# A change to a kernel

A Trainium2 kernel in Tile for eight cores. Each change is traced through the code before it is run; then its result is given, and at the end why.

## The inputs

From the reference program:

~~~python
D_MODEL = 1024
BATCH = 1
SEQ = 512
DEPTH = 2
N_MIXERS = 2
EPS = 1e-6
BLOCK = 128
SWA_HEADS = 16
SWA_KV_HEADS = 2
SWA_HEAD_DIM = 64
WINDOW = 128
SWA_GROUP = SWA_HEADS // SWA_KV_HEADS
SWA_QKV_DIM = (SWA_HEADS + 2 * SWA_KV_HEADS) * SWA_HEAD_DIM
DIFF_HEADS = 8
DIFF_HEAD_DIM = 64
DIFF_QKV_DIM = 3 * DIFF_HEADS * 2 * DIFF_HEAD_DIM
D_FF = 2816
CONV_WIDTH = 3
N_A_LAYERS = (DEPTH + 1) // 2
N_B_LAYERS = DEPTH // 2
kernel_name = "hybrid_swa_sink_diffattn_alibi_convffn"
_drawn_inputs = setup_float32
def setup_float32(seed: int = 0) -> dict:
    key = jax.random.key(0)
    ks = jax.random.split(key, 24)
    f32 = jnp.float32
    def nrm(k, shape, scale):
        return jax.random.normal(k, shape, f32) * scale
    def gain(k, shape):
        return 1.0 + 0.02 * jax.random.normal(k, shape, f32)
    return {
        "x": jax.random.normal(ks[0], (BATCH, SEQ, D_MODEL), f32),
        "mix_pre_g": gain(ks[1], (DEPTH, D_MODEL)),
        "mix_post_g": gain(ks[2], (DEPTH, D_MODEL)),
        "ffn_pre_g": gain(ks[3], (DEPTH, D_MODEL)),
        "ffn_post_g": gain(ks[4], (DEPTH, D_MODEL)),
        "swa_w_qkv": nrm(ks[5], (N_A_LAYERS, D_MODEL, SWA_QKV_DIM), D_MODEL ** -0.5),
        "swa_sinks": nrm(ks[6], (N_A_LAYERS, SWA_HEADS), 1.0),
        "swa_w_o": nrm(ks[7], (N_A_LAYERS, SWA_HEADS * SWA_HEAD_DIM, D_MODEL),
                        (SWA_HEADS * SWA_HEAD_DIM) ** -0.5),
        "diff_w_qkv": nrm(ks[8], (N_B_LAYERS, D_MODEL, DIFF_QKV_DIM), D_MODEL ** -0.5),
        "diff_lam_q1": nrm(ks[9], (N_B_LAYERS, DIFF_HEAD_DIM), 0.1),
        "diff_lam_k1": nrm(ks[10], (N_B_LAYERS, DIFF_HEAD_DIM), 0.1),
        "diff_lam_q2": nrm(ks[11], (N_B_LAYERS, DIFF_HEAD_DIM), 0.1),
        "diff_lam_k2": nrm(ks[12], (N_B_LAYERS, DIFF_HEAD_DIM), 0.1),
        "diff_subln_g": gain(ks[13], (N_B_LAYERS, 2 * DIFF_HEAD_DIM)),
        "diff_w_o": nrm(ks[14], (N_B_LAYERS, DIFF_HEADS * 2 * DIFF_HEAD_DIM, D_MODEL),
                         (DIFF_HEADS * 2 * DIFF_HEAD_DIM) ** -0.5),
        "ffn_w_up": nrm(ks[15], (DEPTH, D_MODEL, 2 * D_FF), D_MODEL ** -0.5),
        "ffn_conv_w": nrm(ks[16], (DEPTH, CONV_WIDTH, 2 * D_FF), CONV_WIDTH ** -0.5),
        "ffn_conv_b": nrm(ks[17], (DEPTH, 2 * D_FF), 0.01),
        "ffn_w_down": nrm(ks[18], (DEPTH, D_FF, D_MODEL), D_FF ** -0.5),
    }
def setup_float32(seed=0):
    import zlib
    import numpy as np
    out = dict(_drawn_inputs(seed))
    spreads = {}
    factors = {'ffn_post_g': 3.284,
     'diff_lam_q1': 20.456,
     'diff_lam_k1': 49.253,
     'diff_subln_g': 40.024,
     'ffn_conv_b': 4.377,
     'diff_lam_q2': 8.0,
     'diff_lam_k2': 8.0}
    for name, (base, spread) in spreads.items():
        noise = np.random.default_rng([zlib.crc32(name.encode()), seed]).standard_normal(out[name].shape)
        drawn = base * np.exp(spread * noise) if base else spread * noise
        out[name] = __import__('jax').numpy.asarray(drawn.astype(out[name].dtype))
    for name, factor in factors.items():
        out[name] = (out[name] * factor).astype(out[name].dtype)
    return out
def setup_inputs():
    return {k: jnp.asarray(v).astype(jnp.bfloat16) for k, v in setup_float32(0).items()}
~~~

## The kernel

This version passes the check below. Parts that the changes do not touch are left out, as marked.

~~~python
import math
from concourse import bass, mybir
BF = mybir.dt.bfloat16
F32 = mybir.dt.float32
ALU = mybir.AluOpType
ACTF = mybir.ActivationFunctionType
GROUPS = [list(range(8))]
P = 128
KT = 8
EPS = 1e-6
LN_EXP = "natural_log_exp_and_others"
GELU = "gelu_apprx_tanh_and_others"
ARS = "abs_reciprocal_sqrt_and_small"
NEG = -1e30
CH = [(0, 128), (128, 128), (256, 96)]
def input_shard_spec():
    axes = ("core_a", "core_b", "hbm")
    return {
        "swa_sinks": (None, axes),
        "ffn_w_down": (None, axes, None),
    }
class Sched:
    def __init__(self, warm):
        self.ops, self.warm = [], warm
    def add(self, cost, fn, deps=(), at=0.0, alloc=(), free=()):
        self.ops.append((cost, fn))
        return len(self.ops) - 1
    def run(self, plan, pe):
        assert sorted(p[0] for p in plan) == list(range(len(self.ops)))
        for n, e, s in plan:
            cost, fn = self.ops[n]
            if e == "PE":
                k = int((s - pe - 0.1) / 0.27)
                if k > 0:
                    self.warm(k)
                pe = s + cost[e]
            fn(e)
# ... lines 38 to 61 left out
def kernel(tc, ins, outs):
    nc = tc.nc
    lam_init = 0.8 - 0.6 * math.exp(-0.3)
    def order(after, before):
        tc.add_manual_dep(
            after.ins,
            before.ins.name,
            mybir.DependencyInfo(mybir.DependencyClass.Sync, mybir.DependencyReason.DATA),
            reason="order",
        )
    def act_set(name):
        nc.scalar.preload_act_table_set(name)
# ... lines 74 to 82 left out
    ):
        wz = cp.tile([P, 512], BF, name="wz")
        nc.vector.memset(wz[:], 0.0)
        wps = wmp.tile([P, 512], F32, name="wps")
        def warm(n, cols=512):
            for _ in range(n):
                nc.tensor.matmul(wps[:, 0:cols], lhsT=wz[:, 0:P], rhs=wz[:, 0:cols], start=True, stop=True)
        def psum(dtype=F32, cols=512):
            return pp.tile([P, cols], dtype, tag="ps", name="ps")
        x = ins["x"]
        wqkv0 = ins["swa_w_qkv"][0].rearrange("(k p) c -> p k c", p=P)
        wkv = wp.tile([P, KT, 256], BF, name="wkv")
        wqr = wp.tile([P, KT, P], BF, name="wqr")
        xT = [wp.tile([P, KT, P], BF, name=f"xT{t}") for t in range(4)]
        gr = cp.tile([P, P], BF, name="gr")
        sk = cp.tile([P, 2], BF, name="sk")
        def load_xT(t):
            nc.sync.dma_start_transpose(out=xT[t][:], in_=x[0, t * P:(t + 1) * P, :])
# ... lines 101 to 110 left out
        xof = wp.tile([P, 512], BF, name="xof")
        def load_own():
            for j in range(2):
                nc.sync.dma_start(out=xof[64 * j:64 * j + 64, :],
                                  in_=x[0, bass.ds(pid * 64, 64), 512 * j:512 * j + 512])
            nc.sync.dma_start(out=gr[16:32, :], in_=ins["ffn_pre_g"].rearrange("l (k p) -> (l k) p", p=P))
            nc.sync.dma_start(out=gr[32:33, :], in_=ins["diff_subln_g"][:, :])
        def load_wo(name):
            t = wp.tile([P, KT, 1024], BF, name=name + "_t", tag="wo", bufs=1)
            src = ins[name][0].rearrange("(k p) c -> p k c", p=P)
            r = []
            for k in range(0, KT, 2):
                r.append(nc.sync.dma_start(out=t[:, k:k + 2, :], in_=src[:, k:k + 2, :]))
            return t, r
        def load_ffn(l):
            up = wp.tile([P, KT, 2, 352], BF, name=f"up{l}")
            src = ins["ffn_w_up"][l].rearrange("(k p) (h f) -> p k h f", p=P, h=2)
            r = []
            for k in range(0, KT, 2):
                for h in range(2):
                    r.append(nc.sync.dma_start(out=up[:, k:k + 2, h, :], in_=src[:, k:k + 2, h, bass.ds(pid * 352, 352)]))
            return up, r
        def load_dn(l):
            r = []
            dn = wp.tile([P, 3, 1024], BF, name=f"dn{l}")
            dsrc = ins["ffn_w_down"][l]
            r.append(nc.sync.dma_start(
                out=dn[:, 0:2, :], in_=dsrc[0:256, :].rearrange("(k p) c -> p k c", p=P)))
            r.append(nc.sync.dma_start(out=dn[0:96, 2, :], in_=dsrc[256:352, :]))
            return dn, r
        gpost2 = {n: cp.tile([P, 2, 512], BF, name=n) for n in ("mix_post_g", "ffn_post_g")}
        gpost = {(n, l): t[:, l, :] for n, t in gpost2.items() for l in range(2)}
        lamt = cp.tile([P, 4, 64], BF, name="lamt")
        cw = cp.tile([P, 704], BF, name="cw")
        cwv = cw[:].rearrange("p (h f) -> p h f", h=2)
        def small_loads():
# ... lines 147 to 154 left out
            for n, t in gpost2.items():
                for j in range(2):
                    nc.sync.dma_start(out=t[64 * j:64 * j + 64],
                                      in_=ins[n][:, j * 512:(j + 1) * 512].unsqueeze(0).broadcast_to([64, 2, 512]))
            for j, n in enumerate(["diff_lam_q1", "diff_lam_k1", "diff_lam_q2", "diff_lam_k2"]):
                nc.sync.dma_start(out=lamt[:, j, :], in_=ins[n][0:1, :].broadcast_to([P, 64]))
        vpid = nc.vector.partition_id()
        ones = cp.tile([P, P], F32, name="ones")
        nc.vector.memset(ones[:], 1.0)
        identf = cp.tile([P, P], F32, name="identf")
        nc.gpsimd.affine_select(out=identf[:], in_=ones[:], compare_op=ALU.is_equal, fill=0.0, base=0,
                                pattern=[[-1, P]], channel_multiplier=1)
        gd = [cp.tile([P, P], F32, name=f"gd{t}") for t in range(4)]
        for t in range(4):
            nc.gpsimd.memset(gd[t][:], 0.0)
        dist = cp.tile([P, 512], F32, name="dist")
        nc.gpsimd.iota(dist[:], pattern=[[-1, 512]], base=384, channel_multiplier=1,
                       allow_small_or_imprecise_dtypes=True)
        epst = cp.tile([P, 1], F32, name="epst")
        nc.vector.memset(epst[:], EPS)
        epso = cp.tile([P, 1], F32, name="epso")
        nc.vector.memset(epso[:], EPS * 2.0 ** -60)
        ident = cp.tile([P, P], BF, name="ident")
        nc.vector.tensor_copy(ident[:], identf[:])
        msk = cp.tile([P, P], F32, name="msk")
        gT = cp.tile([P, 40], F32, name="gT")
        warm(7)
        slt = cp.tile([P, 24], F32, name="slt")
        slo = cp.tile([P, 3], F32, name="slo")
        bsw = cp.tile([P, 2, 256], F32, name="bsw")
        bdf = cp.tile([P, 512], F32, name="bdf")
        wk = wp.tile([P, KT, 64], BF, name="wk")
        wv = wp.tile([P, KT, 64], BF, name="wv")
        wq0 = wp.tile([P, KT, P], BF, name="wq0")
        vkv = (vpid // 4) * 64
        sn0 = [[cp.tile([P, 257], F32, name=f"sn{h}{b}") for b in range(4)] for h in range(2)]
        negsk = cp.tile([P, 2], F32, name="negsk")
        def bias_consts():
# ... lines 193 to 198 left out
            for h in range(2):
                nc.vector.tensor_scalar(out=bsw[:, h, :], in0=dist[:, 256:512], scalar1=slo[:, h:h + 1], scalar2=None,
                                        op0=ALU.mult)
                nc.gpsimd.affine_select(out=bsw[:, h, :], in_=bsw[:, h, :], compare_op=ALU.is_ge, fill=NEG, base=128,
# ... lines 203 to 205 left out
        def sink_consts():
            nc.vector.tensor_scalar(out=negsk[:], in0=sk[:], scalar1=-1.0, scalar2=None, op0=ALU.mult)
            for h in range(2):
                for b in range(4):
                    nc.vector.tensor_copy(sn0[h][b][:, 256:257], negsk[:, h:h + 1])
        def late_bias():
            nc.vector.tensor_scalar(out=bdf[:], in0=dist[:], scalar1=slo[:, 2:3], scalar2=None, op0=ALU.mult)
            nc.gpsimd.affine_select(out=bdf[:], in_=bdf[:], compare_op=ALU.is_ge, fill=NEG, base=384,
                                    pattern=[[-1, 512]], channel_multiplier=1)
            for o, i in ((slice(0, 64), slice(64, 128)), (slice(64, 128), slice(0, 64))):
                nc.vector.tensor_scalar(out=msk[o, i], in0=identf[o, o], scalar1=1.0 / 1024, scalar2=None, op0=ALU.mult)
            nc.vector.tensor_scalar(out=msk[0:64, 0:64], in0=identf[0:64, 0:64], scalar1=1.0 / 1024, scalar2=None,
                                    op0=ALU.mult)
            nc.vector.tensor_scalar(out=msk[64:128, 64:128], in0=identf[64:128, 64:128], scalar1=1.0 / 1024,
                                    scalar2=None, op0=ALU.mult)
        def rstd_of(sps):
            rr = sp.tile([P, 2], F32, name="rr")
            act(rr[:, 1:2], sps[:, 0:1], ACTF.Abs_reciprocal_sqrt, bias=epst[:])
            return rr[:, 1:2]
        H0, H1 = slice(0, 256), slice(256, 512)
        class Post:
            def __init__(self, res, resb, g, pieces, full=True):
                self.res, self.resb, self.g, self.n, self.full = res, resb, g, pieces, full
                self.mg = sp.tile([P, 512], BF, name="mg")
                self.sm = [sp.tile([P, 1], F32, name=f"sm{a}") for a in range(pieces)]
                self.sx = sp.tile([P, 2 * pieces], F32, name="sx")
                self.pm = psum()
                if full:
                    self.px = psum()
            def gain(self, ps, s):
                nc.vector.tensor_tensor(out=self.mg[:, s], in0=ps, in1=self.g[:, s], op=ALU.mult)
            def sq_m(self, a, ps):
                j = sp.tile([P, 256], BF, name="sqs", bufs=2)
                act(j[:, 0:ps.shape[-1]], ps, ACTF.Square, accum_out=self.sm[a][:])
            def dots(self, a, s):
                for i, (v, f) in enumerate(((self.resb, 2.0), (self.mg, 1.0))):
                    j = sp.tile([P, 256], BF, name="sqx", bufs=2)
                    o = 2 * a + i
                    nc.vector.tensor_tensor_reduce(out=j[:, 0:s.stop - s.start], in0=self.mg[:, s], in1=v[:, s],
                                                   scale=f, scalar=0.0 if a == 0 else self.sx[:, o - 2:o - 1],
                                                   op0=ALU.mult, op1=ALU.add, accum_out=self.sx[:, o:o + 1])
            def sum_m(self, a):
                nc.tensor.matmul(self.pm[:, 0:1], lhsT=msk[:], rhs=self.sm[a][:], start=(a == 0),
                                 stop=(a == self.n - 1))
            def sum_x(self):
                nc.tensor.matmul(self.px[:, 0:2], lhsT=msk[:], rhs=self.sx[:, 2 * self.n - 2:2 * self.n], start=True,
                                 stop=True)
            def scales(self, xe):
                self.rs = rstd_of(self.pm)
                t = sp.tile([P, 4], F32, name="tsum")
                nc.vector.tensor_copy(t[:, 0:1], self.px[:, 0:1])
                act(t[:, 1:2], self.px[:, 1:2], ACTF.Identity, scale=self.rs, bias=t[:, 0:1])
                act(t[:, 2:3], t[:, 1:2], ACTF.Abs_reciprocal_sqrt, scale=self.rs, bias=xe)
                self.rs2 = t[:, 2:3]
                self.dgr = sp.tile([P, P], F32, name="dgr", bufs=1)
                nc.vector.tensor_scalar(out=self.dgr[:], in0=identf[:], scalar1=self.rs, scalar2=None, op0=ALU.mult)
                self.t, self.xe0 = t, xe
            def next_xe(self):
                xe = sp.tile([P, 1], F32, name="xe")
                nc.vector.scalar_tensor_tensor(out=xe[:], in0=self.t[:, 1:2], scalar=self.rs, in1=self.xe0,
                                               op0=ALU.mult, op1=ALU.add)
                self.xe = xe
        def full_res(mg, rs, res):
            xf = sp.tile([P, 512], F32, name="xf")
            nc.vector.scalar_tensor_tensor(out=xf[:], in0=mg[:], scalar=rs, in1=res[:], op0=ALU.mult, op1=ALU.add)
            return xf
        def pre_gather(po, gcol, name, table, w1=0):
            dg1 = sp.tile([P, P], BF, name="dg1")
            nc.vector.tensor_scalar(out=dg1[:], in0=ident[:], scalar1=po.rs2, scalar2=None, op0=ALU.mult)
            dg2 = sp.tile([P, P], BF, name="dg2")
            act(dg2[:], po.dgr[:], ACTF.Copy, scale=po.rs2)
            warm(w1)
            dst = [wp.tile([P, 8, P], BF, name=f"{name}{a}", tag=f"hall{a}", bufs=2) for a in range(4)]
            with tc.collective(replica_groups=GROUPS, shared_outs=[d[:] for d in dst], sems=4) as cc:
                incs = []
                for a in range(4):
                    hp = psum()
                    blk = slice(a * P, a * P + P)
                    nc.tensor.matmul(hp[:, 0:P], lhsT=po.resb[:, blk], rhs=dg1[:], start=True, stop=False)
                    nc.tensor.matmul(hp[:, 0:P], lhsT=po.mg[:, blk], rhs=dg2[:], start=False, stop=True)
                    h = sp.tile([P, P], BF, name=f"hs{a}")
                    gv = gT[:, gcol:gcol + 8].rearrange("p (j c) -> p c j", j=2)[:, a, :]
                    nc.vector.tensor_tensor(out=h[:].rearrange("p (j q) -> p j q", j=2),
                                            in0=hp[:, 0:P].rearrange("p (j q) -> p j q", j=2),
                                            in1=gv.unsqueeze(2).broadcast_to([P, 2, 64]), op=ALU.mult)
                    incs.append(cc.remote_dma_broadcast_einops(dst[a][:], h[:], remote_sem=cc.sems[a],
                                                               repeat="R p f -> S p R f"))
                act_set(table)
                warm(5)
                r = full_res(po.mg, po.rs, po.res)
                po.next_xe()
                rb = sp.tile([P, 512], BF, name="xfb")
                act(rb[:], r[:], ACTF.Copy)
                for a in range(4):
                    cc.wait_inc(cc.sems[a], incs[a], acquire=[dst[a][:]])
            views = [d[:].rearrange("p r (k f) -> p r k f", k=2) for d in dst]
            return [(lambda k=k: views[k // 2][:, :, k % 2, :]) for k in range(KT)], (r, rb)
        def kb(k):
            return (k % 2) * 4 + k // 2
        lsum = cp.tile([P, 4], F32, name="lsum")
        neglam = cp.tile([P, 1], F32, name="neglam")
        def late_consts():
            ljunk = cp.tile([P, 64], F32, name="ljunk")
            for j in range(2):
                nc.vector.tensor_tensor_reduce(out=ljunk[:], in0=lamt[:, 2 * j, :], in1=lamt[:, 2 * j + 1, :],
                                               scale=1.0, scalar=0.0, op0=ALU.mult, op1=ALU.add,
                                               accum_out=lsum[:, j:j + 1])
            act(lsum[:, 2:4], lsum[:, 0:2], ACTF.Exp)
            nc.vector.tensor_tensor(out=neglam[:], in0=lsum[:, 3:4], in1=lsum[:, 2:3], op=ALU.subtract)
            nc.vector.tensor_scalar(out=neglam[:], in0=neglam[:], scalar1=-lam_init, scalar2=None, op0=ALU.add)
        pbs, PTs, ptp = {}, {}, {}
        oT = wp.tile([P, 8, 64], BF, name="oT0")
        lsum0 = cp.tile([P, 8], F32, name="lsum0")
        negm0 = cp.tile([P, 8], F32, name="negm0")
        ri0 = cp.tile([P, 8], F32, name="ri0")
        bias_consts()
        gp = psum(BF, 1024)
        nc.tensor.transpose(gp[:, 0:16], gr[0:16, :], ident[0:16, 0:16])
        nc.vector.tensor_copy(gT[:, 0:16], gp[:, 0:16])
        vkva = (nc.scalar.partition_id() // 4) * 64
        warm(2)
        warm(1, 256)
        gTb = cp.tile([P, 8], BF, name="gTb")
        nc.vector.tensor_copy(gTb[:], gp[:, 0:8])
        sink_consts()
        kT = [wp.tile([P, P], BF, name=f"kT0{t}") for t in range(4)]
        qT = [wp.tile([P, P], BF, name=f"qT0{t}") for t in range(4)]
        v0 = [wp.tile([P, 64], BF, name=f"v0{t}") for t in range(4)]
        R = [cp.tile([P, P + 1], F32, name=f"R{t}") for t in range(4)]
        gs0, kqv = {}, {}
        def evac_copy(eng, out, in_, scale=None):
            if eng == "ACT":
                act(out, in_, ACTF.Copy, scale=1.0 if scale is None else scale)
            elif scale is None:
                nc.vector.tensor_copy(out, in_)
            else:
                nc.vector.tensor_scalar(out=out, in0=in_, scalar1=scale, scalar2=None, op0=ALU.mult)
        def w_gain(eng, dst, src, ks):
            n = dst.shape[-1]
            if eng == "DVE":
                nc.vector.tensor_tensor(out=dst[:, ks, :], in0=src["DVE"][:, ks, :],
                                        in1=gTb[:, ks].unsqueeze(2).broadcast_to([P, ks.stop - ks.start, n]),
                                        op=ALU.mult)
            else:
                for k in range(ks.start, ks.stop):
                    act(dst[:, k, :], src["ACT"][:, k, :], ACTF.Copy, scale=gT[:, k:k + 1])
        qps0, sps0, PTs = {}, {}, {}
        def gram(t):
            gs0[t] = psum()
            for k in range(KT):
                for e in range(2):
                    r = slice(64 * e, 64 * e + 64)
                    nc.tensor.matmul(gs0[t][r, 0:64], lhsT=xT[t][:, k, r], rhs=xT[t][:, k, r], start=(k == 0),
                                     stop=(k == KT - 1))
        def gdiag(t):
            for e in range(2):
                r = slice(64 * e, 64 * e + 64)
                nc.vector.tensor_tensor(out=gd[t][r, r], in0=gs0[t][r, 0:64], in1=identf[r, r], op=ALU.mult)
        def rsum(t):
            nc.tensor.matmul(gs0[t][:, 256:256 + P], lhsT=ones[:], rhs=gd[t][:], start=True, stop=True)
            nc.tensor.matmul(gs0[t][:, 256 + P:257 + P], lhsT=gd[t][:], rhs=ones[:, 0:1], start=True, stop=True)
        lnr = [cp.tile([P, P + 1], F32, name=f"lnr{t}") for t in range(4)]
        def k_mm(t):
            kqv[t] = psum()
            for k in range(KT):
                for e in range(2):
                    nc.tensor.matmul(kqv[t][64 * e:64 * e + 64, 0:P], lhsT=wk[:, k, :], rhs=xT[t][:, k, :],
                                     start=(k == 0), stop=(k == KT - 1))
        def v_mm0(t):
            vps0[t] = psum()
            for k in range(KT):
                nc.tensor.matmul(vps0[t][:, 0:64], lhsT=xT[t][:, k, :], rhs=wv[:, k, :], start=(k == 0),
                                 stop=(k == KT - 1))
        vps0 = {}
        def q_mm(t, ks):
            if ks[0] == 0:
                qps0[t] = psum()
            for k in ks:
                nc.tensor.matmul(qps0[t][:, 0:P], lhsT=wq0[:, k, :], rhs=xT[t][:, k, :], start=(k == 0),
                                 stop=(k == KT - 1))
        def evac_k(t):
            nc.vector.tensor_tensor(out=kT[t][:], in0=kqv[t][:, 0:P], in1=R[t][:, 0:P], op=ALU.mult)
        def evac_q(t):
            nc.vector.scalar_tensor_tensor(out=qT[t][:], in0=qps0[t][:, 0:P], scalar=0.125, in1=R[t][:, 0:P],
                                           op0=ALU.mult, op1=ALU.mult)
        def stage_s(b):
            ks = [0] if b == 0 else [b - 1, b]
            for h in range(2):
                ps = sps0[b, h] = psum()
                for j, kt in enumerate(ks):
                    nc.tensor.matmul(ps[:, j * P:j * P + P], lhsT=qT[b][64 * h:64 * h + 64, :],
                                     rhs=kT[kt][64 * h:64 * h + 64, :], start=True, stop=True)
        def stage_m(b, h):
            o = 128 if b == 0 else 0
            c = 2 * b + h
            nc.vector.tensor_tensor_reduce(out=sn0[h][b][:, o:256], in0=sps0[b, h][:, 0:256 - o],
                                           in1=bsw[:, h, o:256], scale=-1.0, scalar=negsk[:, h:h + 1],
                                           op0=ALU.add, op1=ALU.min, accum_out=negm0[:, c:c + 1])
        def stage_x(b, h):
            o = 128 if b == 0 else 0
            c = 2 * b + h
            pb = pbs[b, h] = wp.tile([P, 257], BF, name=f"pb{b}{h}")
            act(pb[:, o:257], sn0[h][b][:, o:257], ACTF.Exp, scale=-1.0, bias=negm0[:, c:c + 1],
                accum_out=lsum0[:, c:c + 1])
        dgd0 = {}
        PT0 = [wp.tile([P, 4, 256], BF, name=f"PT0{h}", tag=f"fs{h}", bufs=1) for h in range(2)]
        dg0 = wp.tile([P, 8, P], BF, name="dg0", tag="fs2", bufs=1)
        def stage_d(b, h, eng):
            c = 2 * b + h
            dg = dgd0[b, h] = dg0[:, 2 * b + h, :]
            evac_copy(eng, dg, ident[:], ri0[:, c:c + 1])
        def stage_p(b, h):
            nj = 1 if b == 0 else 2
            o = 256 - nj * P
            pt = ptp[b, h] = psum()
            for j in range(nj):
                nc.tensor.matmul(pt[:, j * P:(j + 1) * P], lhsT=pbs[b, h][:, o + j * P:o + (j + 1) * P],
                                 rhs=dgd0[b, h], start=True, stop=True)
        def stage_e(b, h, eng):
            w = P if b == 0 else 256
            PTs[b, h] = PT0[h][:, b, :]
            evac_copy(eng, PTs[b, h][:, 0:w], ptp[b, h][:, 0:w])
        opv = {}
        def stage_c(b):
            ks = [0] if b == 0 else [b - 1, b]
            opv[b] = psum()
            for h in range(2):
                for j, kt in enumerate(ks):
                    nc.tensor.matmul(opv[b][64 * h:64 * h + 64, 0:P], lhsT=v0[kt][:],
                                     rhs=PTs[b, h][:, j * P:(j + 1) * P],
                                     start=(j == 0), stop=(j == len(ks) - 1))
        S = Sched(warm)
        at_x = [13.4, 14.4, 17.0, 18.0]
        at_w = 16.1
        wkg = S.add({"DVE": 0.6}, lambda e: w_gain(e, wk, {"DVE": wkv[:, :, bass.ds(vkv, 64)]}, slice(0, 8)))
        wvs = {"ACT": wkv[:, :, bass.ds(vkva + 128, 64)], "DVE": wkv[:, :, bass.ds(vkv + 128, 64)]}
        wvg = [S.add({"DVE": 0.33, "ACT": 0.96}, lambda e, i=i: w_gain(e, wv, wvs, slice(4 * i, 4 * i + 4)))
               for i in range(2)]
        wqg = [S.add({"DVE": 0.335, "ACT": 0.59}, lambda e, i=i: w_gain(e, wq0, {"ACT": wqr, "DVE": wqr},
                                                                        slice(2 * i, 2 * i + 2)), at=at_w)
               for i in range(4)]
        rop, kop, vop, qop = [], [], [], []
        for t in range(4):
            g = S.add({"PE": 0.3}, lambda e, t=t: gram(t), at=at_x[t], alloc=[("g", t)])
            d = S.add({"DVE": 0.27}, lambda e, t=t: gdiag(t), [g])
            r = S.add({"PE": 0.28}, lambda e, t=t: rsum(t), [d])
            l = S.add({"ACT": 0.25}, lambda e, t=t: act(lnr[t][:], gs0[t][:, 256:257 + P], ACTF.Ln, scale=1.0 / 1024,
                                                        bias=epst[:]), [r], free=[("g", t)])
            rr = S.add({"ACT": 0.2}, lambda e, t=t: act(R[t][:], lnr[t][:], ACTF.Exp, scale=-0.5), [l])
            k = S.add({"PE": 0.53}, lambda e, t=t: k_mm(t), [wkg], at=at_x[t], alloc=[("k", t)])
            kop.append(S.add({"DVE": 0.2}, lambda e, t=t: evac_k(t), [k, rr], free=[("k", t)]))
# ... lines 457 to 462 left out
        for b in range(4):
            i = 1 if b else 0
            ks = [kop[b]] + ([kop[b - 1]] if b else [])
            vs = [vop[b]] + ([vop[b - 1]] if b else [])
            sc = S.add({"PE": 0.2 if b else 0.1}, lambda e, b=b: stage_s(b), [qop[b]] + ks, alloc=[("s", b, 0), ("s", b, 1)])
            xs = []
            for h in range(2):
# ... lines 470 to 482 left out
        S.run(PLAN0, 13.4)
        warm(4)
        wo0, ld = load_wo("swa_w_o")
        load_own()
        small_loads()
        gatet = cp.tile([P, 2], F32, name="gatet")
        nc.gpsimd.tensor_copy(gatet[:], lsum0[:, 4:6])
        xe0 = cp.tile([P, 1], F32, name="xe0")
        xsq = cp.tile([P, 2], F32, name="xsq")
        for a, c in enumerate((H0, H1)):
            j = sp.tile([P, 256], BF, name="sqs", bufs=2)
            act(j[:], xof[:, c], ACTF.Square, accum_out=xsq[:, a:a + 1])
        act_set(ARS)
        def a2a(dst, src):
            with tc.collective(replica_groups=GROUPS, shared_outs=[dst[:]], sems=1) as cc:
                inc = cc.remote_dma_broadcast_einops(dst[:], src[:], remote_sem=cc.sems[0],
                                                     rearrange="R p S f -> S p R f")
                cc.wait_inc(cc.sems[0], inc, acquire=[dst[:]])
        oall0 = wp.tile([P, 8, 64], BF, name="oall0")
        a2a(oall0, oT)
        late_bias()
        gp = psum(BF, 1024)
        nc.tensor.transpose(gp[:, 0:33], gr[0:33, :], ident[0:33, 0:33])
        nc.vector.tensor_copy(gT[:, 16:33], gp[:, 16:33])
        sublng = cp.tile([P, 1], F32, name="sublng")
        nc.vector.tensor_scalar(out=sublng[:], in0=gT[:, 32:33], scalar1=1.0 - lam_init, scalar2=None, op0=ALU.mult)
        cp_ps = psum(BF, 1024)
        for h in range(2):
            for m, (o, n) in enumerate(CH):
                nc.tensor.transpose(cp_ps[0:n, (h * 3 + m) * 8:(h * 3 + m) * 8 + 8],
                                    cwv[0:8, h, o:o + n], ident[0:8, 0:8])
        cT = cp.tile([P, 6, 8], F32, name="cT")
        for h in range(2):
            nc.vector.tensor_copy(cT[:, h * 3:h * 3 + 2, :],
                                  cp_ps[:, h * 24:h * 24 + 16].rearrange("p (a b) -> p a b", a=2))
            nc.vector.tensor_copy(cT[0:96, h * 3 + 2, :], cp_ps[0:96, h * 24 + 16:h * 24 + 24])
        xsp = psum()
        for a in range(2):
            nc.tensor.matmul(xsp[:, 0:1], lhsT=msk[:], rhs=xsq[:, a:a + 1], start=(a == 0), stop=(a == 1))
        nc.vector.tensor_scalar(out=xe0[:], in0=xsp[:, 0:1], scalar1=EPS, scalar2=None, op0=ALU.add)
        warm(2)
        PIECES = [slice(0, 192), slice(192, 384), slice(384, 512)]
        def oproj(wo, src):
            pss = [psum() for _ in PIECES]
            first = None
            for ps, c in zip(pss, PIECES):
                n = c.stop - c.start
                for r in range(8):
                    for j in range(2):
                        m = nc.tensor.matmul(ps[64 * j:64 * j + 64, 0:n], lhsT=src[:, r, :],
                                             rhs=wo[:, r, j * 512 + c.start:j * 512 + c.stop], start=(r == 0),
                                             stop=(r == 7))
                        first = first or m
            return pss, first
        def ffn(l, h, up, dn, g, res):
            acts, first = [], []
            tiles = [(m, hf) for m in range(3) for hf in range(2)]
            ups = {}
            def up_mm(t, ks):
                m, hf = t
                o, n = CH[m]
                if t not in ups:
                    ups[t] = psum()
                for k in ks:
                    first.append(nc.tensor.matmul(ups[t][0:n, :], lhsT=up[:, kb(k), hf, o:o + n], rhs=h[k](),
                                                  start=(k == 0), stop=(k == KT - 1)))
            cs, gs = {}, {}
            def conv_i(t):
                m, hf = t
                n = CH[m][1]
                w = cT[0:n, hf * 3 + m, :]
                c = cs[t] = sp.tile([P, 512], BF, name=f"c{hf}")
                act(c[0:n, :], ups[t][0:n, :], ACTF.Identity, scale=w[:, 3 * l + 2:3 * l + 3], bias=w[:, 6 + l:7 + l])
            def conv_s(t):
                m, hf = t
                n = CH[m][1]
                u, c, w = ups[t], cs[t], cT[0:n, hf * 3 + m, :]
                nc.vector.scalar_tensor_tensor(out=c[0:n, 1:512], in0=u[0:n, 0:511], scalar=w[:, 3 * l + 1:3 * l + 2],
                                               in1=c[0:n, 1:512], op0=ALU.mult, op1=ALU.add)
                nc.vector.scalar_tensor_tensor(out=c[0:n, 2:512], in0=u[0:n, 0:510], scalar=w[:, 3 * l:3 * l + 1],
                                               in1=c[0:n, 2:512], op0=ALU.mult, op1=ALU.add)
            def gelu(m):
                n = CH[m][1]
                gs[m] = sp.tile([P, 512], BF, name="gl")
                act(gs[m][0:n, :], cs[m, 0][0:n, :], ACTF.Gelu_apprx_tanh)
            def mult(m):
                n = CH[m][1]
                a = wp.tile([P, 512], BF, name=f"act{m}_{l}", tag=f"act{m}", bufs=1)
                nc.vector.tensor_tensor(out=a[0:n, :], in0=gs[m][0:n, :], in1=cs[m, 1][0:n, :], op=ALU.mult)
                acts.append(a)
# ... lines 573 to 575 left out
            for t in tiles:
                up_mm(t, range(6, 8) if t in tiles[:2] else range(8))
                conv_i(t)
                conv_s(t)
# ... lines 580 to 584 left out
            fsend = [wp.tile([P, 8, P], BF, name=f"fs{l}{a}", tag=f"fs{a}", bufs=1) for a in range(4)]
            recv = [wp.tile([P, 8, P], BF, name=f"rv{l}{a}", tag=f"rv{a}", bufs=1) for a in range(4)]
            with tc.collective(replica_groups=GROUPS, shared_outs=[d[:] for d in recv], sems=4) as cc:
                incs = []
                banks = [[None] * 2 for _ in range(4)]
                def down(a, ms):
                    for s in range(8):
                        if banks[a][s // 4] is None:
                            banks[a][s // 4] = psum()
                        for m in ms:
                            n = CH[m][1]
                            for j in range(2):
                                c0 = j * 512 + a * P
                                nc.tensor.matmul(
                                    banks[a][s // 4][64 * j:64 * j + 64, (s % 4) * P:(s % 4 + 1) * P],
                                    lhsT=acts[m][0:n, s * 64:(s + 1) * 64], rhs=dn[0:n, m, c0:c0 + P],
                                    start=(m == 0 and s % 4 == 0), stop=(m == 2 and s % 4 == 3))
                def send(a):
                    for q in range(2):
                        src = banks[a][q][:].rearrange("p (s f) -> p s f", s=4)
                        if q == 0:
                            nc.vector.tensor_copy(fsend[a][:, 0:4, :], src)
                        else:
                            act(fsend[a][:, 4:8, :], src, ACTF.Copy)
                    incs.append(cc.remote_dma_broadcast_einops(recv[a][:], fsend[a][:], remote_sem=cc.sems[a],
                                                               rearrange="R p S f -> S p R f"))
                for a in range(3):
                    down(a, [0, 1])
                for a in range(3):
                    down(a, [2])
                    send(a)
                down(3, [0, 1, 2])
                send(3)
                for a in range(4):
                    cc.wait_inc(cc.sems[a], incs[a], acquire=[recv[a][:]])
            po = Post(*res, g, 4, full=l == 0)
            for a in range(4):
                fps = psum()
                for r in range(8):
                    nc.tensor.matmul(fps[:, 0:P], lhsT=ident[:], rhs=recv[a][:, r, :], start=(r == 0), stop=(r == 7))
                if 0 < a:
                    po.sum_m(a - 1)
                if a < 2:
                    warm(1)
                c = slice(a * P, a * P + P)
                po.gain(fps[:, 0:P], c)
                po.sq_m(a, fps[:, 0:P])
                if l == 0:
                    po.dots(a, c)
            po.sum_m(3)
            if l == 0:
                po.sum_x()
            return po, first[0]
        def mix_tail(wo, oall, g, res, xe, gcol, name):
            pss, first = oproj(wo, oall)
            po = Post(*res, g, 3)
            pv = [p[:, 0:c.stop - c.start] for p, c in zip(pss, PIECES)]
            for a, c in enumerate(PIECES):
                po.gain(pv[a], c)
                po.sq_m(a, pv[a])
                po.dots(a, c)
            po.sum_m(0)
            po.sum_m(1)
            warm(1)
            po.sum_m(2)
            warm(1)
            po.sum_x()
            po.scales(xe)
            warm(4)
            h, xf = pre_gather(po, gcol, name, GELU)
            return h, xf, po.xe[:], first
        up0, ld_ffn0 = load_ffn(0)
        h1, x1, xe1, gate0 = mix_tail(wo0, oall0, gpost["mix_post_g", 0], (xof, xof), xe0[:], 16, "ha")
        for d in ld_ffn0:
            order(d, gate0)
        dn0, late = load_dn(0)
        po, gate1 = ffn(0, h1, up0, dn0, gpost["ffn_post_g", 0], x1)
        wqkv1 = ins["diff_w_qkv"][0].rearrange("(k p) c -> p k c", p=P)
        wq1 = wp.tile([P, KT, 384], BF, name="wq1")
        for j in range(3):
            late.append(nc.sync.dma_start(out=wq1[:, :, j * P:(j + 1) * P],
                                          in_=wqkv1[:, :, bass.ds(pid * 128 + j * 1024, 128)]))
        up1, r = load_ffn(1)
        late += r
        for d in late:
            order(d, gate1)
        po.scales(xe1)
        warm(3)
        h2, x2 = pre_gather(po, 8, "hb", LN_EXP)
        late_consts()
        qps, kpa, kpb = psum(), psum(), psum()
        spd = {(3, 0): psum(), (3, 1): psum()}
        vps = psum()
        gate2 = None
        for ks in (range(2), range(2, 4), range(4, 6), range(6, 8)):
            for k in ks:
                m = nc.tensor.matmul(qps[:], lhsT=wq1[:, kb(k), 0:P], rhs=h2[k](), start=(k == 0), stop=(k == 7))
                gate2 = gate2 or m
            for k in ks:
                for kp, r0 in ((kpa, 0), (kpb, 4)):
                    nc.tensor.matmul(kp[:, 0:256], lhsT=wq1[:, kb(k), P:2 * P], rhs=h2[k]()[:, r0:r0 + 4, :],
                                     start=(k == 0), stop=(k == 7))
        def v_mm(i):
            for k in range(KT):
                for e in range(2):
                    nc.tensor.matmul(vps[64 * e:64 * e + 64, i * P:(i + 1) * P], lhsT=h2[k]()[:, 2 * i + e, :],
                                     rhs=wq1[:, kb(k), 256:384], start=(k == 0), stop=(k == KT - 1))
        wo1, r = load_wo("diff_w_o")
# ... lines 693 to 695 left out
        qT1 = wp.tile([P, 512], BF, name="qT1")
        act(qT1[:], qps[:], ACTF.Copy, scale=0.125)
        kT1 = wp.tile([P, 512], BF, name="kT1")
        act(kT1[:, H0], kpa[:, H0], ACTF.Copy)
        nc.vector.tensor_copy(kT1[:, H1], kpb[:, H0])
        v1 = wp.tile([P, 4, P], BF, name="v1")
        osb = wp.tile([P, 4, P], BF, name="osb")
        oss = wp.tile([P, 4], F32, name="oss")
        lsd = cp.tile([P, 8], F32, name="lsd")
        negmd = cp.tile([P, 8], F32, name="negmd")
        rid = cp.tile([P, 8], F32, name="rid")
        pds = {}
        def d_m(b):
            nk = (b + 1) * P
            for c in range(2):
                if 0 < b < 3:
                    spd[b, c] = psum()
                o = 256 if b == 0 else 0
                t = spd[max(b, 1), c][:, o:o + nk]
                spd["v", b, c] = t
                nc.tensor.matmul(t, lhsT=qT1[64 * c:64 * c + 64, b * P:(b + 1) * P],
                                 rhs=kT1[64 * c:64 * c + 64, 0:nk], start=True, stop=True)
        def d_a(b):
            nk = (b + 1) * P
            for c in range(2):
                z = 2 * b + c
                sn = sp.tile([P, 512], F32, name=f"sd{c}")
                nc.vector.tensor_tensor_reduce(out=sn[:, 0:nk], in0=spd["v", b, c], in1=bdf[:, 512 - nk:512],
                                               scale=-1.0, scalar=3e38, op0=ALU.add, op1=ALU.min,
                                               accum_out=negmd[:, z:z + 1])
                pb = sp.tile([P, 512], BF, name=f"pd{c}", bufs=3)
                act(pb[:, 0:nk], sn[:, 0:nk], ACTF.Exp, scale=-1.0, bias=negmd[:, z:z + 1], accum_out=lsd[:, z:z + 1])
                pds[b, c] = pb
        dgd = {}
        def d_b(b):
            nc.vector.reciprocal(rid[:, 2 * b:2 * b + 2], lsd[:, 2 * b:2 * b + 2])
            for c in range(2):
                dg = dgd[b, c] = sp.tile([P, P], BF, name=f"dgs{c}")
                l = rid[:, 2 * b + c:2 * b + c + 1]
                if c == 0:
                    nc.vector.tensor_scalar(out=dg[:], in0=ident[:], scalar1=l, scalar2=None, op0=ALU.mult)
                else:
                    nc.vector.tensor_scalar(out=dg[:], in0=ident[:], scalar1=l, scalar2=neglam[:], op0=ALU.mult,
                                            op1=ALU.mult)
        def d_p(b):
            pts = [psum() for _ in range(1 if b < 2 else 2)]
            for j in range(b + 1):
                pt = pts[j // 2][:, (j % 2) * P:(j % 2 + 1) * P]
                for c in range(2):
                    nc.tensor.matmul(pt, lhsT=pds[b, c][:, j * P:(j + 1) * P], rhs=dgd[b, c][:],
                                     start=(c == 0), stop=(c == 1))
            ptp[b] = pts
        def d_e(b):
            nk = (b + 1) * P
            pts = ptp[b]
            PTs[b] = [sp.tile([P, 256], BF, name=f"PT{h}") for h in range(2)]
            w = min(nk, 256)
            nc.vector.tensor_copy(PTs[b][0][:, 0:w], pts[0][:, 0:w])
            if b > 1:
                w = nk - 256
                nc.vector.tensor_copy(PTs[b][1][:, 0:w], pts[1][:, 0:w])
        ops1 = {}
        def d_o(b):
            PT = PTs[b]
            o1 = ops1[b] = psum()
            for j in range(b + 1):
                nc.tensor.matmul(o1[:, 0:P], lhsT=PT[j // 2][:, (j % 2) * P:(j % 2 + 1) * P], rhs=v1[:, j, :], start=(j == 0),
                                 stop=(j == b))
        def d_c(b):
            nc.vector.tensor_scalar(out=osb[:, b, :], in0=ops1[b][:, 0:P], scalar1=2.0 ** 66, scalar2=-(2.0 ** 66),
                                    op0=ALU.min, op1=ALU.max)
        def d_s(b):
            oj = sp.tile([P, P], BF, name="oj")
            act(oj[:], osb[:, b, :], ACTF.Square, scale=2.0 ** -40, accum_out=oss[:, b:b + 1])
        oT1 = wp.tile([P, 8, 64], BF, name="oT1")
        zs = cp.tile([P, 4], F32, name="zs")
        rso = cp.tile([P, 4], F32, name="rso")
        dgt = {}
        def d_z(bs, eng):
            eng.tensor_scalar(out=zs[:, bs], in0=oss[:, bs], scalar1=2.0 ** 48, scalar2=2.0 ** -30,
                              op0=ALU.is_lt, op1=ALU.mult)
        def d_r(bs):
            act(rso[:, bs], oss[:, bs], ACTF.Abs_reciprocal_sqrt, scale=2.0 ** 20 / 128, bias=epso[:])
        def d_g(b, eng):
            dgt[b] = sp.tile([P, P], BF, name=f"dgt{b}")
            eng.tensor_scalar(out=dgt[b][:], in0=ident[:], scalar1=rso[:, b:b + 1], scalar2=zs[:, b:b + 1],
                              op0=ALU.mult, op1=ALU.mult)
        def d_t(b, on_act):
            otp = psum()
            nc.tensor.matmul(otp[:, 0:P], lhsT=osb[:, b, :], rhs=dgt[b][:], start=True, stop=True)
            dst, src = oT1[:, 2 * b:2 * b + 2, :], otp[:, 0:P].rearrange("p (s f) -> p s f", s=2)
            if on_act:
                act(dst, src, ACTF.Copy, scale=sublng[:])
            else:
                nc.vector.tensor_scalar(out=dst, in0=src, scalar1=sublng[:], scalar2=None, op0=ALU.mult)
# ... lines 791 to 846 left out
        oall1 = wp.tile([P, 8, 64], BF, name="oall1")
        a2a(oall1, oT1)
        h3, x3, _, _ = mix_tail(wo1, oall1, gpost["mix_post_g", 1], x2, po.xe[:], 24, "hc")
        po, _ = ffn(1, h3, up1, dn1, gpost["ffn_post_g", 1], x3)
        rs = rstd_of(po.pm)
        xb = [sp.tile([P, 256], BF, name=f"xb{a}") for a in range(2)]
# ... lines 853 to 855 left out
        fall = [wp.tile([P, 8, 256], BF, name=f"fall{a}") for a in range(2)]
# ... lines 857 to 867 left out
~~~

## The check

Each version is built for the chip and then run in the instruction-level simulator with its race detector on. The run must end, and the outputs must be finite and agree with the reference within bounds. A version can fail by a data race, a semaphore race, a deadlock, NaN or inf, wrong values, a read of memory that it has not written, or a refusal by the build. The simulator fills memory that was never written with NaN and refuses most reads of bytes that still belong to an earlier tile. Tile gives a tile its slot at its first write; tiles of one tag take their slots in the order in which the code first writes them, while other ready work may be reordered; a deadlock over slots is found when the kernel is built.

## Change 1, to the kernel above

~~~diff
--- before.py
+++ after.py
@@ -228,33 +228,40 @@
                 self.res, self.resb, self.g, self.n, self.full = res, resb, g, pieces, full
                 self.mg = sp.tile([P, 512], BF, name="mg")
                 self.sm = [sp.tile([P, 1], F32, name=f"sm{a}") for a in range(pieces)]
-                self.sx = sp.tile([P, 2 * pieces], F32, name="sx")
                 self.pm = psum()
                 if full:
+                    self.sx = [sp.tile([P, 2], F32, name=f"sx{a}") for a in range(pieces)]
                     self.px = psum()
-            def gain(self, ps, s):
-                nc.vector.tensor_tensor(out=self.mg[:, s], in0=ps, in1=self.g[:, s], op=ALU.mult)
-            def sq_m(self, a, ps):
-                j = sp.tile([P, 256], BF, name="sqs", bufs=2)
-                act(j[:, 0:ps.shape[-1]], ps, ACTF.Square, accum_out=self.sm[a][:])
-            def dots(self, a, s):
-                for i, (v, f) in enumerate(((self.resb, 2.0), (self.mg, 1.0))):
-                    j = sp.tile([P, 256], BF, name="sqx", bufs=2)
-                    o = 2 * a + i
-                    nc.vector.tensor_tensor_reduce(out=j[:, 0:s.stop - s.start], in0=self.mg[:, s], in1=v[:, s],
-                                                   scale=f, scalar=0.0 if a == 0 else self.sx[:, o - 2:o - 1],
-                                                   op0=ALU.mult, op1=ALU.add, accum_out=self.sx[:, o:o + 1])
+            def piece(self, a, ps, s):
+                n = s.stop - s.start
+                sq = sp.tile([P, 256], BF, name="sqs", bufs=2)[:, 0:n]
+                mg = self.mg[:, s]
+                if not self.full:
+                    act(sq, ps, ACTF.Square, accum_out=self.sm[a][:])
+                nc.vector.tensor_tensor(out=mg, in0=ps, in1=self.g[:, s], op=ALU.mult)
+                if self.full:
+                    act(sq, ps, ACTF.Square, accum_out=self.sm[a][:])
+                    self.dot(a, mg, self.resb[:, s], 0, 2.0)
+                    if a == self.n - 1:
+                        self.dot(a, mg, mg, 1, 1.0)
+                    else:
+                        sq = sp.tile([P, 256], BF, name="sqs", bufs=2)[:, 0:n]
+                        act(sq, mg, ACTF.Square, accum_out=self.sx[a][:, 1:2])
+            def dot(self, a, u, v, i, f):
+                j = sp.tile([P, 256], BF, name="sqx", bufs=2)
+                nc.vector.tensor_tensor_reduce(out=j[:, 0:u.shape[-1]], in0=u, in1=v, scale=f, scalar=0.0,
+                                               op0=ALU.mult, op1=ALU.add, accum_out=self.sx[a][:, i:i + 1])
             def sum_m(self, a):
                 nc.tensor.matmul(self.pm[:, 0:1], lhsT=msk[:], rhs=self.sm[a][:], start=(a == 0),
                                  stop=(a == self.n - 1))
-            def sum_x(self):
-                nc.tensor.matmul(self.px[:, 0:2], lhsT=msk[:], rhs=self.sx[:, 2 * self.n - 2:2 * self.n], start=True,
-                                 stop=True)
+            def sum_x(self, a):
+                nc.tensor.matmul(self.px[:, 0:2], lhsT=msk[:], rhs=self.sx[a][:], start=(a == 0),
+                                 stop=(a == self.n - 1))
             def scales(self, xe):
                 self.rs = rstd_of(self.pm)
                 t = sp.tile([P, 4], F32, name="tsum")
-                nc.vector.tensor_copy(t[:, 0:1], self.px[:, 0:1])
-                act(t[:, 1:2], self.px[:, 1:2], ACTF.Identity, scale=self.rs, bias=t[:, 0:1])
+                nc.vector.scalar_tensor_tensor(out=t[:, 1:2], in0=self.px[:, 1:2], scalar=self.rs, in1=self.px[:, 0:1],
+                                               op0=ALU.mult, op1=ALU.add)
                 act(t[:, 2:3], t[:, 1:2], ACTF.Abs_reciprocal_sqrt, scale=self.rs, bias=xe)
                 self.rs2 = t[:, 2:3]
                 self.dgr = sp.tile([P, P], F32, name="dgr", bufs=1)
@@ -516,11 +523,12 @@
             nc.vector.tensor_copy(cT[:, h * 3:h * 3 + 2, :],
                                   cp_ps[:, h * 24:h * 24 + 16].rearrange("p (a b) -> p a b", a=2))
             nc.vector.tensor_copy(cT[0:96, h * 3 + 2, :], cp_ps[0:96, h * 24 + 16:h * 24 + 24])
-        xsp = psum()
-        for a in range(2):
-            nc.tensor.matmul(xsp[:, 0:1], lhsT=msk[:], rhs=xsq[:, a:a + 1], start=(a == 0), stop=(a == 1))
-        nc.vector.tensor_scalar(out=xe0[:], in0=xsp[:, 0:1], scalar1=EPS, scalar2=None, op0=ALU.add)
         warm(2)
+        def own_sum():
+            xsp = psum()
+            for a in range(2):
+                nc.tensor.matmul(xsp[:, 0:1], lhsT=msk[:], rhs=xsq[:, a:a + 1], start=(a == 0), stop=(a == 1))
+            nc.vector.tensor_scalar(out=xe0[:], in0=xsp[:, 0:1], scalar1=EPS, scalar2=None, op0=ALU.add)
         PIECES = [slice(0, 192), slice(192, 384), slice(384, 512)]
         def oproj(wo, src):
             pss = [psum() for _ in PIECES]
@@ -624,37 +632,33 @@
                     nc.tensor.matmul(fps[:, 0:P], lhsT=ident[:], rhs=recv[a][:, r, :], start=(r == 0), stop=(r == 7))
                 if 0 < a:
                     po.sum_m(a - 1)
+                    if l == 0:
+                        po.sum_x(a - 1)
                 if a < 2:
                     warm(1)
-                c = slice(a * P, a * P + P)
-                po.gain(fps[:, 0:P], c)
-                po.sq_m(a, fps[:, 0:P])
-                if l == 0:
-                    po.dots(a, c)
+                po.piece(a, fps[:, 0:P], slice(a * P, a * P + P))
             po.sum_m(3)
             if l == 0:
-                po.sum_x()
+                po.sum_x(3)
             return po, first[0]
-        def mix_tail(wo, oall, g, res, xe, gcol, name):
+        def mix_tail(wo, oall, g, res, xe, gcol, name, own=None):
             pss, first = oproj(wo, oall)
             po = Post(*res, g, 3)
-            pv = [p[:, 0:c.stop - c.start] for p, c in zip(pss, PIECES)]
-            for a, c in enumerate(PIECES):
-                po.gain(pv[a], c)
-                po.sq_m(a, pv[a])
-                po.dots(a, c)
-            po.sum_m(0)
-            po.sum_m(1)
-            warm(1)
+            for a, (p, c) in enumerate(zip(pss, PIECES)):
+                po.piece(a, p[:, 0:c.stop - c.start], c)
+            for a in range(2):
+                po.sum_m(a)
+                po.sum_x(a)
+            if own:
+                own()
             po.sum_m(2)
-            warm(1)
-            po.sum_x()
+            po.sum_x(2)
             po.scales(xe)
             warm(4)
             h, xf = pre_gather(po, gcol, name, GELU)
             return h, xf, po.xe[:], first
         up0, ld_ffn0 = load_ffn(0)
-        h1, x1, xe1, gate0 = mix_tail(wo0, oall0, gpost["mix_post_g", 0], (xof, xof), xe0[:], 16, "ha")
+        h1, x1, xe1, gate0 = mix_tail(wo0, oall0, gpost["mix_post_g", 0], (xof, xof), xe0[:], 16, "ha", own_sum)
         for d in ld_ffn0:
             order(d, gate0)
         dn0, late = load_dn(0)
~~~

### Trace

1. The hunks, in order.
 - `Post.__init__`: the single `sx` [P, 2*pieces] becomes a list of [P, 2] F32 tiles `sx{a}`, made only when `full`.
 - `gain`, `sq_m` and `dots` become `piece` and `dot`. These touch tags `sqs` and `sqx` (bufs=2 each), `mg`, `sm[a]` and `sx[a]`.
 - `sum_x` takes `a` and accumulates into `px[:, 0:2]` over the pieces.
 - `scales`: a VectorE copy and a ScalarE Identity become one `scalar_tensor_tensor` that writes `t[:, 1:2]`.
 - The `xsp` block becomes `own_sum()`, touching one `ps` slot, `xsq`, `msk` and `xe0`.
 - `ffn` calls `po.piece`, and calls `sum_x(a - 1)` inside the loop when `l == 0`.
 - `mix_tail` gains `own`, interleaves `sum_m` with `sum_x`, and drops two `warm(1)` calls. The first call passes `own_sum`.

2. Who writes `sx[a]` before `sum_x(a)` reads both columns? With three pieces, a=0: `self.dot(a, mg, self.resb[:, s], 0, 2.0)` writes column 0 on VectorE, and `act(sq, mg, ACTF.Square, accum_out=self.sx[a][:, 1:2])` writes column 1 on ScalarE. a=1 does the same. At a=2, `a == self.n - 1` sends column 1 to `self.dot(a, mg, mg, 1, 1.0)`. With n=4, pieces 0 to 2 use ScalarE and piece 3 uses VectorE. Both columns are written in every case, and Tile orders the readers across engines through the tile accesses.

3. Is the total unchanged? Before, the running `scalar=self.sx[:, o - 2:o - 1]` carried the per-partition sum, and one matmul took the last pair. Now each dot starts from `scalar=0.0`, and `start=(a == 0), stop=(a == self.n - 1)` sums the pieces in `px`. `msk` is linear, so the sums agree up to rounding. The scale 2.0 on column 0 and 1.0 on column 1 stay. ScalarE squares the same bf16 `mg` that VectorE multiplied. The values agree.

4. Is `sx` used when it does not exist? With `l == 1` in `ffn`, `full` is false, so `self.sx` and `self.px` are absent. `piece` then takes only the branch `if not self.full:` and the gain, and `sum_x` is guarded by `if l == 0`. `mix_tail` builds `Post(*res, g, 3)` with the default `full=True`. No missing attribute is met.

5. The scratch tiles: does `sqs` with bufs=2 stall for ever? A full piece makes two `sqs` tiles, each with one ScalarE write and no reader. Each is released when that write completes, so the third waits only for the first. `sqs` is [P, 256] BF, and the widest piece is 192 columns. `sqx` has the same width and one or two VectorE writes per piece. No cycle forms here.

6. Two accumulation groups are now open together: `pm` and `px`. Does the second `start` clear the first group's bits? The Trainium skill's PSUM page says a `first_mm` matmul clears the whole 2 KiB bank on the quadrants written. `psum()` makes [P, 512] F32, which is 2048 bytes and one bank, so `pm` and `px` lie in different banks. `own_sum` starts its own group in `xsp`, another bank. `warm` writes `wps`, again another tile. No group clears another.

7. Do the `ps` slots run out in `mix_tail`? The first writes run: three projection tiles, then `pm` at `sum_m(0)`, `px` at `sum_x(0)`, and `xsp` inside `own()`. That gives at most six live. The pool line is left out, but `wps` takes one of the eight banks. The projection tiles are released after their `piece` reads, which need no later `ps` tile. Even with fewer slots, `xsp` waits only on those reads. `xsp` is released by the `xe0` write, before the `hp` tiles.
   In `ffn` with l=0 the order is fps0, fps1, pm, px, fps2, fps3. Each fps is released by its piece, so four slots cover it. No cycle.

8. Is `xe0` written before it is read? `xe0[:]` is passed as an access pattern when `mix_tail` is called. Its first read is the bias of the `Abs_reciprocal_sqrt` in `scales(xe)`, traced after `own()`, whose last line writes `xe0`. `next_xe` reads it later still. `xsq` is written by the two Square activations and `msk` by `late_bias()`, both traced earlier. In the second `mix_tail`, `own=None` and `po.xe[:]` was written by `next_xe`. This closes.

9. Does anything still read `t[:, 0:1]`, which no line now writes? `scales` reads `t[:, 1:2]` and writes `t[:, 2:3]`, which `pre_gather` reads as `po.rs2`, and `next_xe` reads `self.t[:, 1:2]`. No printed line reads column 0, so no unwritten byte is met.

10. Now the operands of the new instruction in `scales`:
   `nc.vector.scalar_tensor_tensor(out=t[:, 1:2], in0=self.px[:, 1:2], scalar=self.rs, in1=self.px[:, 0:1], ...)`.
   `scalar` is `rr[:, 1:2]`, an SBUF pointer scalar. `in0` and `in1` are both columns of `px`, and `self.px = psum()` is in PSUM. Does VectorE accept two? The PSUM page of the Trainium skill says a VectorE instruction may take at most one tensor input from PSUM, and that pointer scalars do not count. Here `in1` is a tensor input, not a pointer scalar, so it falls outside that exception. The removed code kept within the rule: its `tensor_copy` moved `px[:, 0:1]` to SBUF first, and the Identity then read one PSUM input with an SBUF bias.

11. Which outcome follows from it? The page says the chip reads the second input as zeros without reporting an error. If only that were modelled, `t[:, 1:2]` would become rs·Σm² without the cross term 2·res·m. That shifts `rs2` and `next_xe` per row, so wrong values are the second possibility. A check by the builder on operand memories would be met first, before any simulated value. The skill does not say whether the builder makes it. The page states the rule in terms of operands alone, which are fixed at build time.

12. Are the other new VectorE lines legal? The gain has `in0=ps` in PSUM and `in1=self.g` in SBUF. The dots read `mg` and `resb`, both SBUF. `own_sum` reads one PSUM tensor with an immediate. Only `scales` offends, and it is traced on the first `mix_tail`, on every core and every schedule.

13. Weighing. The reordering, the per-piece sums, the slots and `own_sum` all close. The one fault is certain to be present: two PSUM tensor inputs in one VectorE instruction. It is expected to be refused at the build. Wrong values come next, and a pass remains possible if neither the builder nor the simulator enforces the rule.

Verdict before the run: the build refuses it (chance of passing: 15 in 100).

### Result

The version was refused by the build.

~~~text
ValueError: I-810: both tensor inputs of this Vector instruction are in PSUM, and the engine takes the second as zeros. Copy one of them to SBUF first
I-810 was traced at kernel.py:317
~~~

## Trying a fix

Steps 10 and 11 already found this fault. I-810 at kernel.py:317 names the new `scalar_tensor_tensor` in `scales`, whose `in0` and `in1` are columns 1 and 0 of `self.px`. One column has to reach SBUF first; the unused `t[:, 0:1]` can hold it.

~~~diff
--- before.py
+++ after.py
@@ -261,5 +261,6 @@
                 self.rs = rstd_of(self.pm)
                 t = sp.tile([P, 4], F32, name="tsum")
-                nc.vector.scalar_tensor_tensor(out=t[:, 1:2], in0=self.px[:, 1:2], scalar=self.rs, in1=self.px[:, 0:1],
+                nc.vector.tensor_copy(t[:, 0:1], self.px[:, 0:1])
+                nc.vector.scalar_tensor_tensor(out=t[:, 1:2], in0=self.px[:, 1:2], scalar=self.rs, in1=t[:, 0:1],
                                                op0=ALU.mult, op1=ALU.add)
                 act(t[:, 2:3], t[:, 1:2], ACTF.Abs_reciprocal_sqrt, scale=self.rs, bias=xe)
~~~

The copy reads one PSUM column, and the instruction after it then has `px[:, 1:2]` as its only PSUM tensor input, with `t[:, 0:1]` and `self.rs` in SBUF. The value is unchanged and no tile is added, since `tsum` already has four columns. The refusal came before any simulation, so a fault in slots, in `own_sum` or in the interleaved sums could still show, but the trace found each of these closed. A pass is likely. Chance of passing: 88 in 100.

The patched version passed the check.

The pass confirms that one VectorE copy of `px[:, 0:1]` to SBUF is enough, and that no second fault was hidden behind the refusal; the patched version was not run on a chip. The patch cures the fault. It gives up the part of the change that dropped this copy, while the sum stays on VectorE. Restoring the ScalarE `Identity` with its bias in `t[:, 0:1]` would also keep to one PSUM input.

## Why change 1 failed

The deciding rule, that a VectorE instruction may take at most one tensor input from PSUM, comes from the Trainium skill's PSUM page. It depends on the operands alone, so the build can apply it before any value is computed.

Before the change the work was split: the copy moved the cross term to SBUF, and ScalarE read `self.px[:, 1:2]` with `bias=t[:, 0:1]`.

On a chip. The build refuses this version, so no program exists and nothing reaches a chip.

The trace in hindsight. The forecast before the run was right. Step 10 decided it, and step 12 holds in clearing the other new VectorE lines.

Step 5 is false where it says "A full piece makes two `sqs` tiles": the last full piece makes one, because `a == self.n - 1` takes the VectorE dot. Three pieces make five such tiles and four make seven. Its conclusion does not depend on the count.

Step 11 left open whether the builder makes the check; the message settles that it does. Step 7 had no pool line for the `ps` slots; the patched version, whose slot use is the same, built and ran, which agrees with its conclusion.

To carry over. When a change merges a PSUM-to-SBUF copy and a following operation into one VectorE instruction, check where both tensor inputs live: at most one may be in PSUM, and a pointer scalar does not count.
